# Pool step counting around the early token gathers at the start of the expert stage

A Trainium2 kernel in raw Bass, reviewed for correctness before it was run.

## The reference

~~~python
import math
import jax
import jax.numpy as jnp
from jax import lax
import numpy as np
D_MODEL = 1024
BATCH = 1
SEQ = 1024
DEPTH = 1
D_MIX = D_MODEL
GLA_WIDTH = D_MIX // 2
GLA_HEADS = 4
GLA_DV = GLA_WIDTH // GLA_HEADS
GLA_DK = GLA_DV // 2
GLA_GATE_RANK = 16
GLA_TAU = 16.0
GLA_CHUNK = 16
DIFF_WIDTH = D_MIX - GLA_WIDTH
DIFF_HEADS = 4
DIFF_DV = DIFF_WIDTH // DIFF_HEADS
DIFF_DK = DIFF_DV // 2
Q_BLOCK = 128
REL_BUCKETS = 32
REL_MAX_DIST = 128
N_GROUPS = 4
EXPERTS_PER_GROUP = 8
N_EXPERTS = N_GROUPS * EXPERTS_PER_GROUP
TOP_K = 2
D_EXPERT = 512
ROW_BLOCK = 128
EPS = 1e-6
GLA_QK = GLA_HEADS * GLA_DK
GLA_V = GLA_HEADS * GLA_DV
DIFF_QK = DIFF_HEADS * 2 * DIFF_DK
DIFF_V = DIFF_HEADS * DIFF_DV
SPLIT_SIZES = (GLA_QK, GLA_QK, GLA_V, GLA_V, GLA_GATE_RANK, DIFF_QK, DIFF_QK, DIFF_V)
IN_COLS = 2 * GLA_QK + 2 * GLA_V + GLA_GATE_RANK + 2 * DIFF_QK + DIFF_V
kernel_name = 'hybrid_gla_diffattn_hiermoe'
def _split_offsets():
    offs, acc = [], 0
    for s in SPLIT_SIZES[:-1]:
        acc += s
        offs.append(acc)
    return offs
def rms_norm(x, g):
    xf = x.astype(jnp.float32)
    y = xf * lax.rsqrt(jnp.mean(xf * xf, axis=-1, keepdims=True) + EPS)
    return (y * g.astype(jnp.float32)).astype(x.dtype)
def rel_bucket(dist):
    n = jnp.maximum(dist, 0)
    max_exact = REL_BUCKETS // 2
    large = max_exact + (jnp.log(jnp.maximum(n, max_exact).astype(jnp.float32) / max_exact)
                         / math.log(REL_MAX_DIST / max_exact) * (REL_BUCKETS - max_exact)).astype(jnp.int32)
    large = jnp.minimum(large, REL_BUCKETS - 1)
    return jnp.where(n < max_exact, n, large)
def gla_mixer(q, k, v, r, gate_lr, wa2, ba, onorm_g):
    bsz, seq, _ = q.shape
    n_chunks = seq // GLA_CHUNK
    f32 = jnp.float32
    def heads(t, d):
        return t.astype(f32).reshape(bsz, n_chunks, GLA_CHUNK, GLA_HEADS, d).transpose(0, 3, 1, 2, 4)
    log_a = jax.nn.log_sigmoid((gate_lr @ wa2 + ba).astype(f32)) / GLA_TAU
    qh = heads(q, GLA_DK) * (GLA_DK ** -0.5)
    kh = heads(k, GLA_DK)
    vh = heads(v, GLA_DV)
    b = jnp.cumsum(heads(log_a, GLA_DK), axis=3)
    causal = jnp.tril(jnp.ones((GLA_CHUNK, GLA_CHUNK), dtype=bool))
    diff = b[:, :, :, :, None, :] - b[:, :, :, None, :, :]
    decay = jnp.exp(jnp.where(causal[:, :, None], diff, -jnp.inf))
    attn = jnp.einsum('bhntk,bhnsk,bhntsk->bhnts', qh, kh, decay)
    o_intra = jnp.einsum('bhnts,bhnsv->bhntv', attn, vh)
    g_last = b[:, :, :, -1, :]
    k_dec = kh * jnp.exp(g_last[:, :, :, None, :] - b)
    d_state = jnp.einsum('bhnsk,bhnsv->nbhkv', k_dec, vh)
    def step(state, inp):
        g_n, ds_n = inp
        return jnp.exp(g_n)[..., None] * state + ds_n, state
    s0 = jnp.zeros((bsz, GLA_HEADS, GLA_DK, GLA_DV), f32)
    _, s_prev = lax.scan(step, s0, (g_last.transpose(2, 0, 1, 3), d_state))
    o_inter = jnp.einsum('bhntk,nbhkv->bhntv', qh * jnp.exp(b), s_prev)
    o = (o_intra + o_inter).transpose(0, 2, 3, 1, 4).reshape(bsz, seq, GLA_HEADS, GLA_DV)
    o = rms_norm(o, onorm_g).reshape(bsz, seq, GLA_V) * jax.nn.silu(r.astype(f32))
    return o.astype(q.dtype)
def diff_attention(q, k, v, qn_g, kn_g, lq1, lk1, lq2, lk2, subln_g, rel_bias, lambda_init):
    bsz, seq, _ = q.shape
    f32 = jnp.float32
    qh = rms_norm(q.reshape(bsz, seq, DIFF_HEADS, 2, DIFF_DK), qn_g) * (DIFF_DK ** -0.5)
    kh = rms_norm(k.reshape(bsz, seq, DIFF_HEADS, 2, DIFF_DK), kn_g)
    qh = qh.transpose(0, 2, 3, 1, 4)
    kh = kh.transpose(0, 2, 3, 1, 4)
    vh = v.reshape(bsz, seq, DIFF_HEADS, DIFF_DV).transpose(0, 2, 1, 3)
    lam = (jnp.exp(jnp.sum(lq1.astype(f32) * lk1.astype(f32)))
           - jnp.exp(jnp.sum(lq2.astype(f32) * lk2.astype(f32))) + lambda_init)
    n_blocks = seq // Q_BLOCK
    q_blocks = qh.reshape(bsz, DIFF_HEADS, 2, n_blocks, Q_BLOCK, DIFF_DK).transpose(3, 0, 1, 2, 4, 5)
    kpos = jnp.arange(seq)
    def block(args):
        qb, blk = args
        qpos = blk * Q_BLOCK + jnp.arange(Q_BLOCK)
        rel = qpos[:, None] - kpos[None, :]
        bias = rel_bias[rel_bucket(rel)].transpose(2, 0, 1).astype(f32)
        logits = jnp.einsum('bhcqd,bhckd->bhcqk', qb, kh).astype(f32) + bias[None, :, None]
        logits = jnp.where((rel >= 0)[None, None, None], logits, -jnp.inf)
        p = jax.nn.softmax(logits, axis=-1)
        w = p[:, :, 0] - lam * p[:, :, 1]
        return jnp.einsum('bhqk,bhkv->bhqv', w.astype(vh.dtype), vh)
    out = lax.map(block, (q_blocks, jnp.arange(n_blocks)))
    out = out.transpose(1, 0, 3, 2, 4).reshape(bsz, seq, DIFF_HEADS, DIFF_DV)
    out = rms_norm(out, subln_g) * (1.0 - lambda_init)
    return out.reshape(bsz, seq, DIFF_V).astype(q.dtype)
def hier_moe(x, wg, bg, we, be, w1, w3, w2):
    bsz, seq, d = x.shape
    n_tok = bsz * seq
    f32 = jnp.float32
    xt = x.reshape(n_tok, d)
    g_prob = jax.nn.softmax((xt @ wg + bg).astype(f32), axis=-1)
    g_w, g_idx = lax.top_k(g_prob, 1)
    e_logits = (xt @ we + be).astype(f32).reshape(n_tok, N_GROUPS, EXPERTS_PER_GROUP)
    e_sel = jnp.take_along_axis(e_logits, g_idx[:, :, None], axis=1)[:, 0]
    e_w, e_idx = lax.top_k(jax.nn.softmax(e_sel, axis=-1), TOP_K)
    e_w = e_w / jnp.sum(e_w, axis=-1, keepdims=True)
    weights = g_w * e_w
    expert = g_idx * EXPERTS_PER_GROUP + e_idx
    m = n_tok * TOP_K
    flat_e = expert.reshape(m)
    flat_t = jnp.arange(m, dtype=jnp.int32) // TOP_K
    flat_w = weights.reshape(m)
    order = jnp.argsort(flat_e)
    sorted_e = flat_e[order]
    counts = jnp.bincount(flat_e, length=N_EXPERTS)
    padded = (counts + ROW_BLOCK - 1) // ROW_BLOCK * ROW_BLOCK
    pad_end = jnp.cumsum(padded)
    pad_start = pad_end - padded
    start = jnp.cumsum(counts) - counts
    dest = pad_start[sorted_e] + jnp.arange(m) - start[sorted_e]
    n_blocks = -(-m // ROW_BLOCK) + N_EXPERTS
    n_rows = n_blocks * ROW_BLOCK
    row_tok = jnp.full((n_rows,), n_tok, dtype=jnp.int32).at[dest].set(flat_t[order])
    row_w = jnp.zeros((n_rows,), f32).at[dest].set(flat_w[order])
    block_expert = jnp.minimum(
        jnp.searchsorted(pad_end, jnp.arange(n_blocks) * ROW_BLOCK, side='right'), N_EXPERTS - 1)
    x_rows = jnp.concatenate([xt, jnp.zeros((1, d), xt.dtype)], axis=0)[row_tok]
    x_rows = x_rows.reshape(n_blocks, ROW_BLOCK, d)
    def expert_block(args):
        xb, e = args
        hdn = jax.nn.silu(xb @ w1[e]) * (xb @ w3[e])
        return hdn @ w2[e]
    y = lax.map(expert_block, (x_rows, block_expert)).reshape(n_rows, d)
    out = jnp.zeros((n_tok + 1, d), f32).at[row_tok].add(y.astype(f32) * row_w[:, None])[:n_tok]
    return out.astype(x.dtype).reshape(bsz, seq, d)
def setup_inputs(seed: int = 0) -> dict:
    key = jax.random.key(seed)
    ks = jax.random.split(key, 24)
    f32 = jnp.float32
    def nrm(k, shape, scale):
        return jax.random.normal(k, shape, f32) * scale
    def gain(k, shape):
        return 1.0 + nrm(k, shape, 0.02)
    L = DEPTH
    return {
        'x': nrm(ks[0], (BATCH, SEQ, D_MODEL), 1.0),
        'rel_bias': nrm(ks[1], (REL_BUCKETS, DIFF_HEADS), 0.2),
        'norm1_g': gain(ks[2], (L, D_MODEL)),
        'w_in': nrm(ks[3], (L, D_MODEL, IN_COLS), D_MODEL ** -0.5),
        'gla_wa2': nrm(ks[4], (L, GLA_GATE_RANK, GLA_QK), GLA_GATE_RANK ** -0.5),
        'gla_ba': nrm(ks[5], (L, GLA_QK), 0.01),
        'gla_onorm_g': gain(ks[6], (L, GLA_DV)),
        'diff_qnorm_g': gain(ks[7], (L, DIFF_DK)),
        'diff_knorm_g': gain(ks[8], (L, DIFF_DK)),
        'diff_lq1': nrm(ks[9], (L, DIFF_DK), 0.1),
        'diff_lk1': nrm(ks[10], (L, DIFF_DK), 0.1),
        'diff_lq2': nrm(ks[11], (L, DIFF_DK), 0.1),
        'diff_lk2': nrm(ks[12], (L, DIFF_DK), 0.1),
        'diff_subln_g': gain(ks[13], (L, DIFF_DV)),
        'w_out': nrm(ks[14], (L, D_MIX, D_MODEL), D_MIX ** -0.5),
        'norm2_g': gain(ks[15], (L, D_MODEL)),
        'moe_wg': nrm(ks[16], (L, D_MODEL, N_GROUPS), D_MODEL ** -0.5),
        'moe_bg': nrm(ks[17], (L, N_GROUPS), 0.01),
        'moe_we': nrm(ks[18], (L, D_MODEL, N_EXPERTS), D_MODEL ** -0.5),
        'moe_be': nrm(ks[19], (L, N_EXPERTS), 0.01),
        'moe_w1': nrm(ks[20], (L, N_EXPERTS, D_MODEL, D_EXPERT), D_MODEL ** -0.5),
        'moe_w3': nrm(ks[21], (L, N_EXPERTS, D_MODEL, D_EXPERT), D_MODEL ** -0.5),
        'moe_w2': nrm(ks[22], (L, N_EXPERTS, D_EXPERT, D_MODEL), D_EXPERT ** -0.5),
    }
def reference(x, rel_bias, norm1_g, w_in, gla_wa2, gla_ba, gla_onorm_g, diff_qnorm_g, diff_knorm_g,
              diff_lq1, diff_lk1, diff_lq2, diff_lk2, diff_subln_g, w_out, norm2_g,
              moe_wg, moe_bg, moe_we, moe_be, moe_w1, moe_w3, moe_w2):
    h = x
    offsets = _split_offsets()
    for l in range(DEPTH):
        xn = rms_norm(h, norm1_g[l])
        proj = xn @ w_in[l]
        gq, gk, gv, gr, glr, dq, dk, dv = jnp.split(proj, offsets, axis=-1)
        o_gla = gla_mixer(gq, gk, gv, gr, glr, gla_wa2[l], gla_ba[l], gla_onorm_g[l])
        lambda_init = 0.8 - 0.6 * math.exp(-0.3 * l)
        o_diff = diff_attention(dq, dk, dv, diff_qnorm_g[l], diff_knorm_g[l], diff_lq1[l], diff_lk1[l],
                                diff_lq2[l], diff_lk2[l], diff_subln_g[l], rel_bias, lambda_init)
        h = h + jnp.concatenate([o_gla, o_diff], axis=-1) @ w_out[l]
        h = h + hier_moe(rms_norm(h, norm2_g[l]), moe_wg[l], moe_bg[l], moe_we[l], moe_be[l],
                         moe_w1[l], moe_w3[l], moe_w2[l])
    return h
_drawn_inputs = setup_inputs
def setup_inputs(seed=0):
    import zlib
    import numpy as np
    out = dict(_drawn_inputs(seed))
    spreads = {}
    factors = {'gla_ba': 8.0,
     'gla_onorm_g': 10.887,
     'diff_knorm_g': 2.703,
     'diff_lq1': 3.679,
     'diff_lk1': 5.705,
     'diff_subln_g': 8.842,
     'moe_bg': 21.143,
     'moe_be': 13.865,
     'diff_lk2': 5.018,
     'norm2_g': 4.009}
    for name, (base, spread) in spreads.items():
        noise = np.random.default_rng([zlib.crc32(name.encode()), seed]).standard_normal(out[name].shape)
        drawn = base * np.exp(spread * noise) if base else spread * noise
        out[name] = jnp.asarray(drawn.astype(out[name].dtype))
    for name, factor in factors.items():
        out[name] = (out[name] * factor).astype(out[name].dtype)
    return out
~~~

## The kernel before

This version failed with a data race:

~~~text
RaceCondition: Single-core race (core 0)
READ(slot_rows_60) without proper synchronization with prior op WRITE(slot_rows_60) which is Pool instruction #258, but this READ is only synchronized with Pool instructions through #255.
Prior Instruction I-7367 :  PL TensorCopy wait:S[main_shared]>=8 out=[dt.bfloat16@slot_rows_60_set+1347:[[1536, 128], [6, 32]]] in=[dt.float32@main_weight_136_set:[[32, 128], [1, 32]]]  update:S[main_pool_step]++1
Current Instruction I-7369 :  PL TensorTensor wait:S[main_pool_step]>=103 out=[dt.float32@main_weight_136_set:[[32, 128], [1, 32]]] in=[dt.float32@main_weight_136_set:[[32, 128], [1, 32]], dt.bfloat16@slot_rows_60_set+1347:[[1536, 128], [6, 32]]] op=AluOpType.subtract  update:S[main_pool_step]++1
~~~

Parts that the change does not touch are left out, as marked.

~~~python
import math
from contextlib import ExitStack
import numpy as np
import concourse.bass as bass
from concourse import mybir
F32 = mybir.dt.float32
F32R = mybir.dt.float32r
BF16 = mybir.dt.bfloat16
U32 = mybir.dt.uint32
I32 = mybir.dt.int32
ALU = mybir.AluOpType
ACT = mybir.ActivationFunctionType
AX = mybir.AxisListType
P = 128
SEQ = 1024
D = 1024
T = SEQ // P
KD = D // P
HG = 4
GDK, GDV = 64, 128
HD = 4
DDK, DDV = 64, 128
GR = 16
TAU = 16.0
EPS = 1e-6
LAMBDA_INIT = 0.8 - 0.6 * math.exp(-0.3 * 0)
NG, EPG = 4, 8
NE = NG * EPG
DE = 512
KE = DE // P
NEG = -1e30
BUCKETS, MAX_DIST = 32, 128
CAP = 96
MORE = -(-SEQ // CAP) - 1
REL = 3 * P
CW = 256
CHUNKS_E, WC = 6, 2048
NROUTE = 6
NONE = 64 * P
GQ, GK, GV, GRC, GLR, DQ, DK, DV = 0, 256, 512, 1024, 1536, 1552, 2064, 2576
# ... lines 41 to 48 left out
MAP = {"dqT": 20, "dkT": 36, "dv": 52, "slot": 68, "xh": 132, "xl": 164,
       "slot_rows": 196, "place": 199, "iota_slot": 222, "counts": 222.375}
RAW_PAIRS = ((200, 104, 152), (168, 120, 136))
EXPERTS = {"w_high1": 20, "w_high2": 28, "xT_high0": 36, "xT_high1": 39, "xT_low0": 42, "xT_low1": 45, "sl": 48,
           "hd": 50, "hT_high": 52, "hT_low": 53.5, "y0": 55, "o_hT": 59, "o_xT": 60.5, "onehot0": 64, "onehot1": 65.5,
           "small": 67, "w_low1": 68, "w_low2": 76, "w_high0": 84, "w_low0": 92, "y1": 100, "xg0": 186, "xg1": 190}
END = 223.9
def mem(nc, c, stage, hold):
# ... lines 57 to 65 left out
    def ps(name, shape, dt=F32):
        return hold.enter_context(nc.psum_tensor(f"{stage}_{name}", shape, dt))
    sems = []
    def sem(name):
        sems.append(nc.alloc_semaphore(f"{stage}_{name}"))
# ... lines 71 to 76 left out
def build(nc, a):
    with ExitStack() as top:
        def keep(name, shape, dt=F32):
            return top.enter_context(nc.sbuf_tensor(name, shape, dt))
        def dram(name, shape, dt=F32):
            return nc.dram_tensor(name, shape, dt, kind="Internal").ap()
        def place(name, shape, dt=F32):
            return nc.alloc_sbuf_tensor_at(name, shape, dt, offset=int(MAP[name] * 1024))
        s = {
# ... lines 86 to 106 left out
            "raw_in": [[nc.alloc_semaphore(f"raw_in{u}{c}") for c in range(CHUNKS_E)] for u in range(2)],
        }
        with ExitStack() as c:
            tools = mem(nc, c, "main", top)
            front = stage_front(nc, a, s, tools)
            experts = stage_experts(nc, a, s, tools, front)
            with nc.Block() as block:
                @block.sync
                def _(sp):
                    front["sync"](sp)
                    experts["sync"](sp)
                @block.tensor
                def _(pe):
                    front["tensor"](pe)
                    experts["tensor"](pe)
                @block.scalar
                def _(act):
                    front["scalar"](act)
                    experts["scalar"](act)
                @block.gpsimd
                def _(pool):
                    front["gpsimd"](pool)
                    experts["gpsimd"](pool)
                @block.vector
                def _(dve):
                    front["vector"](dve)
                    experts["vector"](dve)
        with ExitStack() as c:
            experts["overflow"](mem(nc, c, "overflow", top)[2])
            nc.clear_and_free_semaphores([done for each in s["raw_in"] for done in each])
CHUNKS = [("gr", "w_in", GRC), ("dk", "w_in", DK), ("dv", "w_in", DV), ("dq", "w_in", DQ), ("gqk", "w_in", GQ),
          ("gv", "w_in", GV), ("out", "w_out", 0), ("out", "w_out", 512)]
NORMED = ("dk", "dq")
SPILLED = ("gr", "gqk", "gv")
BY_ACT = ("glr",) + SPILLED
UNITS = [(name, ch, t) for ch, (name, _, _) in list(enumerate(CHUNKS))[:6] for t in range(T)]
UNITS[T:T] = [("glr", 0, i) for i in range(2)]
UNITS[T + 4:T + 4] = [("z", 0, i) for i in range(4)]
INDEX = {(name, t): i for i, (name, _, t) in enumerate(UNITS)}
CHUNK_END = [INDEX[name, T - 1] + 1 for name, _, _ in CHUNKS[:6]]
AHEAD = INDEX["dq", 2] + 1
N = HD * T
STEPS = N + 3
# ... lines 150 to 162 left out
def stage_front(nc, a, s, tools):
# ... lines 164 to 203 left out
    RING = 3
# ... lines 205 to 216 left out
    E_B, E_MQ, E_MK, E_OFF, E_LAST = range(5)
    st = sb("st", [P, 2, 5, 2, P], kib=176)
    QD, KD_, QO, QI, KL = range(5)
# ... lines 220 to 307 left out
    placed, shared, weighed, flagged = sem("placed"), sem("shared"), sem("weighed"), sem("flagged")
    own = {"dve": 0, "pool": 0}
    def dve_then(dve, ins):
        own["dve"] += 1
        ins.then_inc(dve_step, 1)
        dve.wait_ge(dve_step, own["dve"])
    def pool_then(pool, ins):
        own["pool"] += 1
        ins.then_inc(pool_step, 1)
        pool.wait_ge(pool_step, own["pool"])
    xn_rows = s["xn2_dram"].rearrange("(t p) d -> t p d", p=P)
    h_rows = a["out"].rearrange("b (t p) d -> (b t) p d", p=P)
# ... lines 320 to 363 left out
    def shares(dve, t):
        V = nc.vector
# ... lines 366 to 373 left out
        V.scalar_tensor_tensor(out=weight[:], in0=one[:, 1, :], scalar=w[:, 1:2], in1=weight[:], op0=ALU.mult,
                               op1=ALU.add).then_inc(shared, 1)
    def total_counts():
        nc.vector.tensor_copy(counts[:, 0:NE], pc[0:1, :])
        nc.vector.tensor_reduce(counts[:, NE:NE + 1], pc[0:1, :], AX.X, ALU.max)
    def weights_of(pool, t):
        pool.wait_ge(shared, t + 1)
        pool_then(pool, nc.gpsimd.tensor_copy(rows[:, t, :, 3], weight[:]))
        pool_then(pool, nc.gpsimd.tensor_tensor(weight[:], weight[:], rows[:, t, :, 3], ALU.subtract))
        pool_then(pool, nc.gpsimd.tensor_copy(rows[:, t, :, 4], weight[:]))
        pool_then(pool, nc.gpsimd.tensor_tensor(weight[:], weight[:], rows[:, t, :, 4], ALU.subtract))
        nc.gpsimd.tensor_copy(rows[:, t, :, 5], weight[:]).then_inc(weighed, 1)
    def sync(sp):
# ... lines 387 to 772 left out
    def scalar(act):
# ... lines 774 to 851 left out
        def make_factors(n):
# ... lines 853 to 856 left out
            E = nc.scalar.activation
# ... lines 858 to 991 left out
    def gpsimd(pool):
        def q_root(i):
            m = q_number[i]
            pool.wait_ge(q_summed, m + 1)
            if m >= 2:
                pool.wait_ge(q_normed, m - 1)
            pool_then(pool, nc.gpsimd.tensor_scalar(q_rs[:, m % 2, :], q_ss[:, m % 2, :], EPS * DDK, None, ALU.add))
            nc.gpsimd.tensor_tensor(q_rs[:, m % 2, :], q_rs[:, m % 2, :], s["minus_half"][:],
                                    ALU.pow).then_inc(q_rstd, 1)
        def o_root(n):
# ... lines 1002 to 1007 left out
            pool.wait_ge(o_shifted, n + 1)
            pool_then(pool, nc.gpsimd.tensor_tensor(o_rs[:, i:i + 1], o_rs[:, i:i + 1], s["minus_half"][:, 0:1],
                                                    ALU.pow))
            nc.gpsimd.tensor_tensor(o_rs[:, i:i + 1], o_rs[:, i:i + 1], inv[:, n % 4:n % 4 + 1],
# ... lines 1012 to 1018 left out
        for t in range(T):
            pool.wait_ge(squared, t + 1)
            pool_then(pool, nc.gpsimd.tensor_scalar(rs[:, t:t + 1], ss[:, t:t + 1], 1.0 / D, EPS, ALU.mult, ALU.add))
            nc.gpsimd.tensor_tensor(rs[:, t:t + 1], rs[:, t:t + 1], s["minus_half"][:, 0:1],
                                    ALU.pow).then_inc(rstd_ready, 1)
# ... lines 1024 to 1047 left out
        def g_root(n):
            pool.wait_ge(g_summed, n + 1)
            if n >= 1:
                pool.wait_ge(gated, n)
            pool_then(pool, nc.gpsimd.tensor_scalar(g_rs[:], g_ss[:], EPS * GDV, None, ALU.add))
            nc.gpsimd.tensor_tensor(g_rs[:], g_rs[:], s["minus_half"][:, 0:HG], ALU.pow).then_inc(g_rstd, 1)
        def h_root(t):
            pool.wait_ge(h_squared, 2 * t + 2)
            pool_then(pool, nc.gpsimd.tensor_scalar(h_rs[:, t:t + 1], h_ss[:, 0, t:t + 1], h_ss[:, 1, t:t + 1],
                                                    EPS * D, ALU.add, ALU.add))
            nc.gpsimd.tensor_tensor(h_rs[:, t:t + 1], h_rs[:, t:t + 1], s["minus_half"][:, 0:1],
# ... lines 1059 to 1082 left out
        for n in range(1, T + 1):
            if n >= 2:
                flags(n - 2)
            if n == T:
                weights_of(pool, n - 2)
            h_root(n - 1)
            if n < T:
                g_root(n)
                if n >= 2:
                    weights_of(pool, n - 2)
        flags(T - 1)
    def vector(dve):
# ... lines 1095 to 1160 left out
        def maxima(n):
# ... lines 1162 to 1164 left out
            for comp in range(2):
# ... lines 1166 to 1168 left out
                nc.vector.tensor_reduce(nmax[:, n % 2, comp:comp + 1], score[comp][:, 0:nk], AX.X, ALU.max,
                                        negate=True).then_inc(max_ready[comp], 1)
        def weights(n):
            nk, i = (item(n)[1] + 1) * P, n % 2
            dve.wait_ge(exp_done[0], n + 1)
# ... lines 1174 to 1316 left out
        def position(t):
            V = nc.vector
# ... lines 1319 to 1350 left out
        nc.vector.tensor_copy(relf[:], pf[:, 0:REL]).then_inc(rel_step, 1)
        dve.wait_ge(rel_step, 1)
        nc.vector.tensor_scalar(relf[:, 1:REL], relf[:, 1:REL], relf[:, 0:1], None,
                                ALU.subtract).then_inc(rel_step, 1)
        dve.wait_ge(rel_step, 2)
        nc.vector.memset(relf[:, 0:1], 0.0)
        nc.vector.memset(relf[:, REL - P + 1:REL], NEG).then_inc(masked, 1)
        lam_part(0)
        for i in range(T, AHEAD):
            name, ch, t = UNITS[i]
            if name == "z":
                dve.wait_ge(abs_ready, t + 1)
                nc.vector.tensor_scalar(minz[:, t // 2, t % 2 * 512:t % 2 * 512 + 512], bank(i),
                                        ba[:, t // 2:t // 2 + 1], 0.0, ALU.add, ALU.min).then_inc(free_dve, 1)
                if t == 3:
                    lam_part(1)
            elif name in NORMED:
                q_sum(i)
                q_norm(i)
            elif name == "dv":
                dve.wait_ge(unit_ready, i + 1)
                nc.vector.tensor_copy(dv[:, t, :], bank(i)).then_inc(free_dve, 1)
            if i == INDEX["dk", 3]:
                dve.wait_ge(filled, 9)
                dve.wait_ge(log_step, 2)
                dve.wait_ge(free_dve, freed[INDEX["z", 3]])
                dve_then(dve, nc.vector.tensor_tensor(minz[:], minz[:], absz[:], ALU.subtract))
            if i in (INDEX["dk", 5], INDEX["dk", 6]):
                p = i - INDEX["dk", 5]
                nc.vector.tensor_tensor_scan(b[:, p, :], keepsum[:], minz[:, p, :], 0.0, ALU.mult,
                                             ALU.add).then_inc(b_ready, 1)
            if name in ("dk", "dv") and t in (2, 4):
                weight_low(ch + 1, (t - 2) // 2)
            if i == INDEX["dv", 7]:
                dve.wait_ge(turned, 1)
                for j in range(2):
                    nc.vector.tensor_copy(bias[:, 2 * j:2 * j + 2, :], score[j][:, 512:1024].rearrange(
                        "p (h x) -> p h x", h=2)).then_inc(prepared, 1)
        dve.wait_ge(prepared, 4)
        for m in range(STEPS):
            if 1 <= m < N + 1:
                weights(m - 1)
            for i in ended_in(m - 1):
                if i in q_number:
                    q_norm(i)
            if m < N:
                maxima(m)
            if m >= 3:
                norm(m - 3)
            for i in ended_in(m):
                if i in q_number:
                    q_sum(i)
            if m in split_at:
                weight_low(*split_at[m])
            if m == N - 1:
                exponents(0)
                dve_then(dve, nc.vector.memset(sc[:], 0.0))
                nc.vector.memset(state[:], 0.0).then_inc(state_ready, 1)
            if m == N:
                scale_qk(0)
            if m in (N, N + 1):
                weight_low(7, N + 1 - m)
        mask(0)
        turned_low("d", 0)
        exponents(1)
        scale_qk(1)
        carry(0)
        g_sum(0)
        g_norm(0)
        dve.wait_ge(g2_in, 16)
        dve_then(dve, nc.vector.tensor_scalar(g2[:], g2[:], D ** 0.5, None, ALU.mult))
        dve.wait_ge(router_in, 16 * (4 + KD))
        nc.vector.scalar_tensor_tensor(out=wr[:], in0=wr[:], scalar=D ** 0.5,
                                       in1=g2T[:].unsqueeze(2).to_broadcast([P, KD, NG + NE]), op0=ALU.mult,
                                       op1=ALU.mult).then_inc(prepared, 1)
        for n in range(1, T + 1):
            turned_low("g", n - 1)
            if n < T:
                mask(n)
                turned_low("d", n)
                if n + 1 < T:
                    exponents(n + 1)
            if n >= 2:
                route(n - 2)
            if n == T:
                shares(dve, n - 2)
            add(n - 1, 0)
            add(n - 1, 1)
            if n == T:
                position(n - 2)
            if n < T:
                if n + 1 < T:
                    scale_qk(n + 1)
                carry(n)
                if n >= 2:
                    position(n - 2)
            h_norm(n - 1)
            if n < T:
                g_sum(n)
                g_norm(n)
                if n >= 2:
                    shares(dve, n - 2)
            logits(n - 1)
        route(T - 1)
        last_positions()
    banks = {"pid": pm[0][:], "px": [pm[1][:], gc], "ph": [pt[:].rearrange("p j x -> p (j x)"), po[:]], "pt": pl,
             "py": acc}
    after = {"g_taken": g_taken, "state_ready": state_ready, "g_normed": g_normed, "h_squared": h_squared,
             "xn_out": xn_out, "h_out": h_out, "flagged": flagged, "weighed": weighed, "r_made": r_made, "pool_step": pool_step}
    return {"sync": sync, "tensor": tensor, "scalar": scalar, "gpsimd": gpsimd, "vector": vector, "banks": banks,
            "after": after, "shares": shares, "total_counts": total_counts, "weights": weights_of, "pool_then": pool_then}
def expert_weights(a, name, e):
    k = KE if name == "moe_w2" else KD
    return a[name][0][bass.ds(e, 1)].rearrange("a (p k) f -> (a p) k f", k=k)
def load_chunk(sp, a, s, e, u, c):
    w = expert_weights(a, ("moe_w1", "moe_w2", "moe_w3")[c // 2], e - 1 if c in (2, 3) else e)
    sp.dma_start(s["raw_pair"][u][c // 2][:, c % 2, :], w.rearrange("p (c k) f -> p c (k f)", c=2)[:, c % 2, :]) \
        .then_inc(s["raw_in"][u][c], 16)
def chunks_of(e):
    return (2, 3) if isinstance(e, int) and e == NE else (0, 1, 4, 5) if isinstance(e, int) and e == 0 \
        else range(CHUNKS_E)
def stage_experts(nc, a, s, tools, front):
    sb, ps, sem = tools
    raw, raw_in = s["raw_pair"], s["raw_in"]
    banks, after = front["banks"], front["after"]
    small = [EXPERTS["small"]]
    def at(name, shape, dt=F32):
        return sb(name, shape, dt, kib=EXPERTS[name])
    def tiny(name, shape, dt=F32):
        small[0] += 1 / 32
        return sb(name, shape, dt, kib=small[0] - 1 / 32)
    wh = [at(f"w_high{i}", [P, WC], F32R) for i in range(3)]
    wl = [at(f"w_low{i}", [P, WC], F32R) for i in range(3)]
    onehot = [at(f"onehot{u}", [P, T, CAP], BF16) for u in range(2)]
    row = [tiny(f"row{u}", [CAP, NROUTE]) for u in range(4)]
    token = [tiny(f"token{u}", [CAP, 1], U32) for u in range(2)]
    dest = [tiny(f"dest{u}", [CAP, 1], U32) for u in range(4)]
    wrow = [tiny(f"wrow{u}", [CAP, 1]) for u in range(4)]
    shifted_place = tiny("shifted_place", [P, T])
    list_start = sb("list_start", [P, MORE], kib=67.75)
    fresh = sb("fresh", [CAP, MORE], kib=67.8125)
    xg = [at(f"xg{u}", [CAP, D]) for u in range(2)]
    xTh = [at(f"xT_high{u}", [P, KD, CAP], F32R) for u in range(2)]
    xTl = [at(f"xT_low{u}", [P, KD, CAP], F32R) for u in range(2)]
    sl, hd = at("sl", [CAP, DE]), at("hd", [CAP, DE])
    hTh, hTl = at("hT_high", [P, KE, CAP], F32R), at("hT_low", [P, KE, CAP], F32R)
    y = [at(f"y{u}", [CAP, D]) for u in range(2)]
    o_xT_all, o_hT_all = at("o_xT", [P, KD, CAP]), at("o_hT", [P, KE, CAP])
    def four(bank):
        return bank.rearrange("p (j x) -> p j x", j=4)[:, :, 0:CAP]
    pid = banks["pid"][0:CAP, 0:NROUTE]
    px = [four(bank) for bank in banks["px"]]
    ph = [bank[0:CAP] for bank in banks["ph"]]
    pt = four(banks["pt"])
    py = [bank[0:CAP] for bank in banks["py"]]
    ident, rows, place, counts, iota = s["ident"], s["slot_rows"], s["place"], s["counts"], s["iota_slot"]
    class Sems:
        def __init__(self, k, sem, passed):
            self.onehot = sem(f"onehot_ready{k}")
            self.ids_mm = sem(f"ids_mm{k}")
            self.row_ready = sem(f"row_ready{k}")
            self.targets = sem(f"targets{k}")
            self.ids = sem(f"ids_ready{k}")
            self.passed = passed
            self.xg_in = [sem(f"xg_in{k}{u}") for u in range(2)]
            self.x_mm = sem(f"x_transposed{k}")
            self.silu = sem(f"silu_ready{k}")
            self.hd = sem(f"hidden_ready{k}")
            self.h_mm = sem(f"hidden_transposed{k}")
            self.y_ready = sem(f"y_ready{k}")
            self.y_out = [sem(f"y_out{k}{u}") for u in range(2)]
    def pick(q, e, n, u, src=None):
        places = place[:, bass.ds(e, 1), :].rearrange("p a t -> p (a t)") if src is None else src
        nc.vector.tensor_tensor(onehot[u][:], iota[:].unsqueeze(1).to_broadcast([P, T, CAP]),
                                places.unsqueeze(2).to_broadcast([P, T, CAP]),
                                ALU.is_equal).then_inc(q.onehot, 1)
    def ids_mm(pe, q, e, n, u):
        pe.wait_ge(q.onehot, n + 1)
        for t in range(T):
            last = nc.tensor.matmul(pid[:], onehot[u][:, t, :],
                                    rows[:, t, bass.ds(e, 1), :].rearrange("p a r -> p (a r)"),
                                    start=(t == 0), stop=(t == T - 1))
        last.then_inc(q.ids_mm, 1)
    def ids(dve, q, n, u, v):
        dve.wait_ge(q.ids_mm, n + 1)
        nc.vector.tensor_copy(row[v][:], pid[:]).then_inc(q.row_ready, 1)
        dve.wait_ge(q.row_ready, n + 1)
        nc.vector.scalar_tensor_tensor(out=token[u][:], in0=row[v][:, 0:1], scalar=row[v][:, 2:3],
                                       in1=row[v][:, 1:2], op0=ALU.add, op1=ALU.add).then_inc(q.ids, 1)
    def targets(dve, q, n, u, v):
        V = nc.vector
        V.scalar_tensor_tensor(out=wrow[v][:], in0=row[v][:, 3:4], scalar=row[v][:, 4:5],
                               in1=row[v][:, 5:6], op0=ALU.add, op1=ALU.add).then_inc(q.targets, 1)
        V.scalar_tensor_tensor(out=dest[v][:], in0=row[v][:, 0:1], scalar=0.0,
                               in1=row[v][:, 1:2], op0=ALU.add, op1=ALU.add).then_inc(q.targets, 1)
    bound = {}
    def set_bounds(pool):
        bound["x"] = pool.to_reg(SEQ - 1)
        bound["y"] = pool.to_reg(SEQ - 1)
    def gather(pool, q, ids_ready, n, u):
        pool.wait_ge(ids_ready, n + 1)
        pool.sem_inc(q.passed, 1)
        nc.gpsimd.indirect_dma_start(xg[u][:], None, s["xn2_dram"],
                                     bass.IndirectOffsetOnAxis(token[u][:, 0:1], 0),
                                     bounds_check=bound["x"], oob_is_err=False).then_inc(q.xg_in[u], 16)
    def x_transposes(pe, q, n, u, arrived):
        pe.wait_ge(q.xg_in[u], arrived)
        for g in range(2):
            for j in range(4):
                last = nc.tensor.transpose(px[g][:, j, :], xg[u][:].rearrange(
                    "p (c k) -> p k c", k=KD)[:, 4 * g + j, :], ident[0:CAP, 0:CAP])
            last.then_inc(q.x_mm, 1)
    def h_transposes(pe, q, n):
        pe.wait_ge(q.hd, n + 1)
        for j in range(KE):
            last = nc.tensor.transpose(pt[:, j, :], hd[:].rearrange("p (c k) -> p k c", k=KE)[:, j, :],
                                       ident[0:CAP, 0:CAP])
        last.then_inc(q.h_mm, 1)
    def scatter(pool, q, done, n, u, v, per_list=2):
        pool.wait_ge(done.targets, per_list * n + per_list)
        pool.wait_ge(done.y_ready, 2 * n + 2)
# ... lines 1572 to 1583 left out
    def some(n, k):
        return n >= k if isinstance(n, int) else True
    q = Sems("", sem, after["pool_step"])
    w_high, w_low = sem("w_high_ready"), sem("w_low_ready")
    chunk_used = sem("chunk_used")
# ... lines 1589 to 1641 left out
    def list_tokens(pe, e):
        pe.wait_ge(q.onehot, e + 1)
        if e == 0:
            pe.wait_ge(after["flagged"], T)
            pe.wait_ge(after["r_made"], 10)
            pe.wait_ge(after["g_taken"], T)
        else:
            pe.wait_ge(listed, e)
# ... lines 1650 to 1653 left out
    def list_weights(pe, e):
        if e == 0:
            pe.wait_ge(after["weighed"], T)
            pe.wait_ge(listed, 2)
        else:
# ... lines 1659 to 1749 left out
            dve.wait_ge(xT_high, 2 * e + g + 1)
            nc.vector.tensor_tensor(xTl[u][:, 4 * g:4 * g + 4, :], px[g][:],
                                    xTh[u][:, 4 * g:4 * g + 4, :].bitcast(F32),
                                    ALU.subtract).then_inc(xT_low, 1)
    def dve_expert(dve, e, r, j, last, tail=False):
        u = j % 2
        if some(e, 1):
            dve.wait_ge(chunk_used, number(e - 1, 5) + 1)
            hidden(dve, q, e - 1)
            if not tail:
                low(dve, e, u, 2)
            dve.wait_ge(hT_high, e)
            nc.vector.tensor_tensor(hTl[:], pt[:], hTh[:].bitcast(F32), ALU.subtract).then_inc(hT_low, 1)
            low(dve, e, u, 2 if tail else 3)
        if tail:
            return
        low(dve, e, u, 4)
        if isinstance(e, int) and e == 0:
            for k in range(2):
                list_row(dve, k)
                pick(q, k + 2, k + 2, k)
            for k in range(2):
                dve_targets(dve, k, 0, k)
            dve_x(dve, 1, 1)
            dve_ids(dve, 2, 1, 2)
            dve_targets(dve, 2, 1, 2)
        elif not (last and j >= 2):
            dve_targets(dve, e + 2, r + 1, (j + 2) % 4)
        if some(e, 1) and not (last and j == 3):
            dve_x(dve, e + 1, 1 - u)
        if not (last and j >= 1):
            dve_ids(dve, e + 3, pair(r, j, 3), (j + 3) % 4)
        low(dve, e, u, 5)
        if not (last and j == 3):
            low(dve, e + 1, 1 - u, 0)
        if not last:
            pick(q, e + 4, e + 4, u)
        if not (last and j == 3):
            low(dve, e + 1, 1 - u, 1)
        else:
            low(dve, e + 1, 1 - u, 3)
    def list_token(dve, e):
        dve.wait_ge(list_mm, e + 1)
        nc.vector.tensor_copy(row[e][:, 0:3], pid[:, 0:3]).then_inc(listed, 1)
        dve.wait_ge(listed, e + 1)
        nc.vector.scalar_tensor_tensor(out=token[e][:], in0=row[e][:, 0:1], scalar=row[e][:, 2:3],
                                       in1=row[e][:, 1:2], op0=ALU.add, op1=ALU.add).then_inc(q.ids, 1)
    def list_row(dve, e):
        dve.wait_ge(q.ids_mm, e + 1)
        nc.vector.tensor_copy(row[e][:, 3:6], pid[:, 3:6]).then_inc(q.row_ready, 1)
    def dve_ids(dve, e, r, j):
        if some(e, 2):
            dve.wait_ge(q.xg_in[j % 2], 16 * r)
        ids(dve, q, e, j % 2, j)
    def dve_targets(dve, e, r, j):
        if some(e, 4):
            dve.wait_ge(q.y_out[j % 2], 16 * (r - 1))
        targets(dve, q, e, j % 2, j)
    def pool_gather(pool, e, u):
        if some(e, 2):
            pool.wait_ge(q.x_mm, 2 * (e - 1))
        gather(pool, q, q.ids, e, u)
    def pool_expert(pool, e, r, j, last, tail=False):
        u = j % 2
        if not (tail or (last and j >= 1)):
            pool_gather(pool, e + 3, 1 - u)
        if some(e, 1):
            if some(e, 2):
                pool.wait_ge(q.y_out[u], 16 * r)
            scatter(pool, q, q, e - 1, 1 - u, (j - 1) % 4)
    def pair(r, j, d):
        return r + (j + d) // 2 - j // 2
    def over_experts(eng, expert):
        for j in range(4):
            expert(eng, j, j // 2, j, False)
        with eng.Fori(1, NE // 4 - 1) as i:
            for j in range(4):
                expert(eng, 4 * i + j, 2 * i + j // 2, j, False)
        for j in range(4):
            e = NE - 4 + j
            expert(eng, e, e // 2, j, True)
        expert(eng, NE, NE // 2, 0, True, tail=True)
    def sync(sp):
        for u in range(2):
            sp.wait_ge(q.xg_in[u], 16)
        for chunk in (2, 3, 4, 5):
            load_chunk(sp, a, s, 1, 1, chunk)
        over_experts(sp, sp_expert)
    def tensor(pe):
        for e in range(2):
            list_tokens(pe, e)
        pe.wait_ge(after["state_ready"], T + 1)
        pe_x(pe, 0, 0, 0)
        over_experts(pe, pe_expert)
    def scalar(act):
        for chunk in range(2):
            high(act, 0, 0, 0, chunk)
        act_x(act, 0, 0)
        over_experts(act, act_expert)
    def gpsimd(pool):
        set_bounds(pool)
        pool.wait_ge(after["g_normed"], T)
        pool.wait_ge(after["state_ready"], T + 1)
        for u in range(2):
            front["pool_then"](pool, nc.gpsimd.memset(xg[u][:], 0.0))
        for u in range(2):
            pool.wait_ge(after["xn_out"][u], 16 * (T // 2))
            pool.wait_ge(after["h_out"][u], 16 * (T // 2))
        for e in range(2):
            pool_gather(pool, e, e)
        front["weights"](pool, T - 1)
        pool_gather(pool, 2, 0)
        over_experts(pool, pool_expert)
        for u in range(2):
            pool.wait_ge(q.y_out[u], 16 * (NE // 2))
    def vector(dve):
        dve.wait_ge(after["h_squared"], 2 * T)
        for e in range(2):
            pick(q, e, e, e)
        for e in range(2):
            list_token(dve, e)
        for chunk in range(2):
            low(dve, 0, 0, chunk)
        dve_x(dve, 0, 0)
        front["shares"](dve, T - 1)
        front["total_counts"]()
        over_experts(dve, dve_expert)
    def overflow(sem):
        o = Sems("o", sem, sem("pool_passed"))
        turn, starts, shift = sem("turn"), sem("starts"), sem("shifted")
        o_w_in = [sem(f"ow_in{c}") for c in range(3)]
        o_xT, o_gated, o_hT, o_down = sem("oxT_ready"), sem("ogated"), sem("ohT_ready"), sem("oy_product")
        class moved:
            passed, xg_in, y_out = o.passed, [sem("oxg_moved")], [sem("oy_moved")]
        def items(eng, item, skip):
            most = eng.value_load(counts[0:1, NE:NE + 1], min_val=0, max_val=SEQ)
            with eng.If(most > CAP):
                with eng.Fori(0, NE) as e:
                    count = eng.value_load(counts[0:1, bass.ds(e, 1)], min_val=0, max_val=SEQ)
                    with eng.Fori(0, MORE) as k:
                        n = MORE * e + k
                        with eng.If(count > CAP * (k + 1)):
                            item(eng, e, k, n)
                        with eng.Else():
                            skip(eng, n)
                        eng.nop()
                    eng.nop()
                eng.nop()
            eng.nop()
        def back_to_zero(pool, which):
            pool.dma_reset(range(which.num, which.num + 1))
            pool.sem_clear(which)
        def own(eng, n, *counted):
            if n is not None:
                eng.wait_ge(turn, n + 1)
            for which, amount in counted:
                eng.sem_inc(which, amount)
        with ExitStack() as b:
            block = b.enter_context(nc.Block())
            @block.sync
            def _(sp):
                def item(sp, e, k, n):
                    sp.wait_ge(turn, n + 1)
                    for c, name in enumerate(("moe_w1", "moe_w2", "moe_w3")):
                        sp.dma_start(raw[0][c][:], expert_weights(a, name, e).rearrange(
                            "p (c k) f -> p c (k f)", c=2)).then_inc(o_w_in[c], 16)
                items(sp, item, lambda eng, n: own(eng, n, *((w_in, 16) for w_in in o_w_in)))
            @block.tensor
            def _(pe):
                def item(pe, e, k, n):
                    ids_mm(pe, o, e, n, 0)
                    x_transposes(pe, o, n, 0, n + 1)
                    pe.wait_ge(o_xT, 2 * n + 2)
                    for m in range(2):
                        pe.wait_ge(o_w_in[2 * m], 16 * (n + 1))
                        for kx in range(KD):
                            last = nc.tensor.matmul(ph[m][:], o_xT_all[:, kx, :], raw[0][2 * m][:, kx // 4, :]
                                                    .rearrange("p (k f) -> p k f", f=DE)[:, kx % 4, :],
                                                    start=(kx == 0), stop=(kx == KD - 1))
                        last.then_inc(o_gated, 1)
                    h_transposes(pe, o, n)
                    pe.wait_ge(o_w_in[1], 16 * (n + 1))
                    pe.wait_ge(o_hT, n + 1)
                    for g in range(2):
                        for kx in range(KE):
                            last = nc.tensor.matmul(py[g][:], o_hT_all[:, kx, :], raw[0][1][:, kx // 2, :].rearrange(
                                "p (k f) -> p k f", f=D)[:, kx % 2, g * 512:g * 512 + 512],
                                start=(kx == 0), stop=(kx == KE - 1))
                    last.then_inc(o_down, 1)
                items(pe, item, lambda eng, n: own(eng, n, (o.ids_mm, 1), (o.x_mm, 2), (o_gated, 2), (o.h_mm, 1),
                                                   (o_down, 1)))
            @block.scalar
            def _(act):
                def item(act, e, k, n):
                    for g in range(2):
                        act.wait_ge(o.x_mm, 2 * n + g + 1)
                        nc.scalar.copy(o_xT_all[:, 4 * g:4 * g + 4, :], px[g][:]).then_inc(o_xT, 1)
                    act.wait_ge(o_gated, 2 * n + 1)
                    silu(act, o)
                    act.wait_ge(o_down, n + 1)
                    for g in range(2):
                        weighted(act, o, g, 0, 0)
                items(act, item, lambda eng, n: own(eng, n, (o_xT, 2), (o.silu, 1), (o.y_ready, 2)))
            @block.gpsimd
            def _(pool):
                def item(pool, e, k, n):
                    gather(pool, moved, o.ids, n, 0)
                    pool.wait_ge(moved.xg_in[0], 16)
                    back_to_zero(pool, moved.xg_in[0])
                    pool.sem_inc(o.xg_in[0], 1)
                    scatter(pool, moved, o, n, 0, 0, per_list=3)
                    pool.wait_ge(moved.y_out[0], 16)
                    back_to_zero(pool, moved.y_out[0])
                    pool.sem_inc(turn, 1)
                set_bounds(pool)
                pool.sem_inc(turn, 1)
                items(pool, item, lambda eng, n: own(eng, None, (o.xg_in[0], 1), (turn, 1)))
            @block.vector
            def _(dve):
                for k in range(MORE):
                    last = nc.vector.memset(list_start[:, k:k + 1], float(min(CAP * (k + 1), SEQ - CAP)))
# ... lines 1971 to 1975 left out
                def item(dve, e, k, n):
# ... lines 1977 to 1990 left out
                    nc.vector.tensor_copy(o_hT_all[:], pt[:]).then_inc(o_hT, 1)
                items(dve, item, lambda eng, n: own(eng, n, (shift, 1), (o.onehot, 1), (o.row_ready, 1), (o.ids, 1), (o.targets, 3),
                                                    (o.hd, 1), (o_hT, 1)))
    return {"sync": sync, "tensor": tensor, "scalar": scalar, "gpsimd": gpsimd, "vector": vector,
            "overflow": overflow}
INPUTS = ["x", "rel_bias", "norm1_g", "w_in", "gla_wa2", "gla_ba", "gla_onorm_g", "diff_qnorm_g",
          "diff_knorm_g", "diff_lq1", "diff_lk1", "diff_lq2", "diff_lk2", "diff_subln_g", "w_out", "norm2_g",
          "moe_wg", "moe_bg", "moe_we", "moe_be", "moe_w1", "moe_w3", "moe_w2"]
def kernel(**inputs):
# ... lines 2000 to 2004 left out
    a = {n[3:]: nc.dram_tensor(n, v.shape, mybir.dt.from_np(v.dtype), kind="ExternalInput").ap()
         for n, v in arrays.items()}
    a["out"] = nc.dram_tensor("out", (1, SEQ, D), F32, kind="ExternalOutput").ap()
# ... lines 2008 to 2011 left out
~~~

## The change

The first two token gathers are issued before the last routing weights are split into bf16 parts, so that expert input loading starts early. Each gather also raises the Pool step semaphore that `pool_then` uses to order Pool's own instructions. The change exports the shared `own` counter and adds one to it for each early gather. The waits inside `weights_of` then ask for the value that includes those increments.

~~~diff
--- before.py
+++ after.py
@@ -1457,9 +1457,9 @@
              "py": acc}
     after = {"g_taken": g_taken, "state_ready": state_ready, "g_normed": g_normed, "h_squared": h_squared,
              "xn_out": xn_out, "h_out": h_out, "flagged": flagged, "weighed": weighed, "r_made": r_made, "pool_step": pool_step}
     return {"sync": sync, "tensor": tensor, "scalar": scalar, "gpsimd": gpsimd, "vector": vector, "banks": banks,
-            "after": after, "shares": shares, "total_counts": total_counts, "weights": weights_of, "pool_then": pool_then}
+            "after": after, "shares": shares, "total_counts": total_counts, "weights": weights_of, "pool_then": pool_then, "own": own}
 def expert_weights(a, name, e):
     k = KE if name == "moe_w2" else KD
     return a[name][0][bass.ds(e, 1)].rearrange("a (p k) f -> (a p) k f", k=k)
 def load_chunk(sp, a, s, e, u, c):
@@ -1856,8 +1856,9 @@
             pool.wait_ge(after["xn_out"][u], 16 * (T // 2))
             pool.wait_ge(after["h_out"][u], 16 * (T // 2))
         for e in range(2):
             pool_gather(pool, e, e)
+            front["own"]["pool"] += 1
         front["weights"](pool, T - 1)
         pool_gather(pool, 2, 0)
         over_experts(pool, pool_expert)
         for u in range(2):
~~~

## The check

The check is the build for the chip, then a run in the instruction-level simulator with its race detector on. The run must end, and the outputs must be finite and agree with the reference within bounds. The ways it can end:

A. it passes
B. a data race: two accesses to the same memory (SBUF, PSUM or DRAM) that nothing orders, a PSUM bank conflict among them
C. a semaphore race: a wait that different increments can meet, or an increment or clear that is not ordered with a wait and can change what the wait sees
D. deadlock or hang: instructions wait on each other for ever, whether the build finds the cycle, the simulator stops, or the run times out
E. NaN or inf turns up in an output or on the way
F. wrong values: finite, but they differ from the reference by more than the check allows
G. a read of memory that was never written or still holds another tile's data, or an access out of bounds
H. the build refuses the kernel: no space, an operand or instruction that the hardware rules do not allow, or a check of the builder such as low-precision accumulation
I. the chip stops the program with an error

## The review, before the run

**The reported fault.** `q = Sems("", sem, after["pool_step"])` makes `q.passed` the same semaphore as `pool_step`, and `gather` runs `pool.sem_inc(q.passed, 1)`.
- In the old version the first copy in `weights_of` is number 103 in `own`. The two gathers had already added 2, so `>=103` was met by the first gather's increment.
- Now `own` is 102 after the `xg` memsets and 104 after the loop. The copy makes it 105, and `>=105` needs 102 + 2 + 1, so that copy must have completed. The next three `pool_then` calls ask for 106, 107 and 108. Safe.

**Later Pool increments.** `pool_gather(pool, 2, 0)` and the gathers in `pool_expert` still raise `pool_step` uncounted. No `pool_then` is visible after `weights_of(T - 1)` in the main block, and overflow uses `pool_passed`. All visible increments come from Pool, and every earlier `pool_then` increment was waited for before the next `sem_inc`, so a semaphore race is unlikely.

**Order of tracing.** `own["pool"]` changes only in the Pool body. The front's Pool code is traced before the experts', and the additions sit outside `Fori`. Safe.

**Deadlock.**
- Gathers 0 and 1 need `q.ids` 1 and 2 from `list_token`, which does not need the weights.
- `weights_of(T-1)` needs `shared` 8, issued by DVE before `over_experts`. The old failure shows `shared>=8` being reached.
- PE's `list_weights(0)` needs `weighed` 8, which Pool now gives. No cycle seen.

**Gather buffers.** The `xg` memsets are waited for before the gathers. Gather 2 reuses `xg[0]` after `x_mm >= 2`. `token[0]` is rewritten only after `xg_in[0] >= 16`. Safe.

**Slot rows.** Pool writes columns 3 to 5 of tile 7 after both token lists are read, since the gathers waited on `q.ids`. PE's weight listing waits for `weighed`. Safe in the lines shown.

**First DVE expert trip.** The old run stopped before reaching this code. For e = 0, DVE issues:
1. `list_row(0)`, then `pick(2)`
2. `list_row(1)`, then `pick(3)`
3. `targets(0)`, then `targets(1)`

`list_row` ends with `nc.vector.tensor_copy(row[e][:, 3:6], pid[:, 3:6]).then_inc(q.row_ready, 1)` and no wait follows. `targets` reads `row[v][:, 3:4]`, `row[v][:, 4:5]` and `row[v][:, 5:6]`, and contains no wait. `dve_targets` waits only when `some(e, 4)` holds, which is false for 0 and 1.

- `row[0]` is probably covered. `list_row(1)` waits for `ids_mm >= 2`, and PE must wait for the first copy before it overwrites `pid`. That wait lies in lines not shown.
- `row[1]` is not covered. Its copy brings `row_ready` to 2. Then come `pick(3)`, two instructions of `targets(0)`, and the read of `row[1]`. DVE makes no wait in that stretch. The next wait on `row_ready` is `>= 3`, inside `dve_ids(2)`, after the read.

The sibling paths do wait: `ids` has `dve.wait_ge(q.row_ready, n + 1)` and `list_token` has `dve.wait_ge(listed, e + 1)`. The Trainium skill's VectorE page says the pipeline drain between DVE instructions does not make a same-engine read-after-write safe, though one intervening op hid the effect on the chip. The detector's earlier message counts what semaphores prove, and it fired on two instructions of one engine. Three intervening instructions carry no such proof.

**Counts.** `list_row` gives `row_ready` 1 and 2, and `ids(2)` makes 3. `targets` adds 2 per expert, matching `per_list=2`. Safe.

**Numerics, shapes, build.** The change adds no instruction, and the split of the weights into three bf16 parts is unchanged.

**Least trusted place:** `list_row(1)` followed by `targets(1)` on `row[1][:, 3:6]`, with no wait for `row_ready >= 2`. The edit does not touch it, but the run should now reach it.

A 0.20, B 0.64, C 0.03, D 0.04, E 0.01, F 0.04, G 0.02, H 0.01, I 0.01

Forecast: B

## The result

The version failed with a data race.

~~~text
RaceCondition: Single-core race (core 0)
READ(main_row1_175) without proper synchronization with prior op WRITE(main_row1_175) which is DVE instruction #821, but this READ is only synchronized with DVE instructions through #819.
Prior Instruction I-9222 : DVE TensorCopy wait:S[main_ids_mm]>=2 out=[dt.float32@main_row1_175_set+3:[[6, 96], [1, 3]]] in=[dt.float32@main_pm0_set+3:[[512, 96], [1, 3]]]  update:S[main_row_ready]++1
Current Instruction I-9226 : DVE TensorScalarPtr out=[dt.float32@main_wrow1_185_set:[[1, 96], [1, 1]]] in=[dt.float32@main_row1_175_set+3:[[6, 96], [1, 1]], dt.float32@main_row1_175_set+4:[[6, 96], [1, 1]], dt.float32@main_row1_175_set+5:[[6, 96], [1, 1]]] op0=AluOpType.add reverse0=False op1=AluOpType.add reverse1=False apply_transpose=False is_tensor_scalar_addr=False is_scalar_tensor_tensor=True is_tensor_tensor_scan=False negate_second_output=False  update:S[main_targets]++1
~~~

## The repair

A later version passed the same check. Against the failing version:

~~~diff
--- before.py
+++ after.py
@@ -1762,18 +1762,19 @@
             nc.vector.tensor_tensor(hTl[:], pt[:], hTh[:].bitcast(F32), ALU.subtract).then_inc(hT_low, 1)
             low(dve, e, u, 2 if tail else 3)
         if tail:
             return
         low(dve, e, u, 4)
         if isinstance(e, int) and e == 0:
             for k in range(2):
                 list_row(dve, k)
                 pick(q, k + 2, k + 2, k)
+            dve.wait_ge(q.row_ready, 2)
             for k in range(2):
                 dve_targets(dve, k, 0, k)
             dve_x(dve, 1, 1)
             dve_ids(dve, 2, 1, 2)
             dve_targets(dve, 2, 1, 2)
         elif not (last and j >= 2):
             dve_targets(dve, e + 2, r + 1, (j + 2) % 4)
         if some(e, 1) and not (last and j == 3):
             dve_x(dve, e + 1, 1 - u)
~~~

## Why

**The fault.** On the first expert trip (`e == 0`) DVE copies the weight columns of the first two rows. It then adds those columns up with no wait on the second copy. The writer is in `list_row`: `nc.vector.tensor_copy(row[e][:, 3:6], pid[:, 3:6]).then_inc(q.row_ready, 1)`. The reader is in `targets`: `in0=row[v][:, 3:4], scalar=row[v][:, 4:5]`, with `in1=row[v][:, 5:6]`. `targets` contains no wait, and the only one in `dve_targets` is behind `if some(e, 4):`, which is false for 0 and 1.

**Matching the message.** The order on DVE is:
1. `list_row(0)` copy
2. `pick(2)`
3. `list_row(1)` copy
4. `pick(3)`
5. `targets(0)`, two instructions
6. `targets(1)`, first instruction

The prior instruction, I-9222, writes `main_row1` from element 3 after `main_ids_mm` reaches 2, so it is the copy of `list_row(1)`. Four places later comes the first instruction of `targets(1)`. I-9226 is four later as well, writes `main_wrow1` and reads elements 3, 4 and 5 of `main_row1`.

With #821 as the copy of `list_row(1)`, #820 is `pick(2)` and #819 is the copy of `list_row(0)`. The detector holds DVE synchronised through #819 only. So the first copy is known to be complete and the second is not. That fits a PE wait on the first copy before PE overwrites `pid`, seen by DVE through `ids_mm >= 2`. That PE wait lies in lines left out, so the route is an inference. It would also explain why the read of `row0` in `targets(0)` was not reported.

The second copy brings `row_ready` to 2, but DVE does not wait on that semaphore before the read. The next such wait is the `>= 3` in `ids`, reached through `dve_ids(dve, 2, 1, 2)`, which comes after both `targets` calls.

**Relation to the change.** The reviewed edit touches none of these lines; the race was already in the older text. In the old run the failing instruction was in `weights_of` for the last tile, before its increment of `weighed`. PE's `list_weights(0)` waits for `weighed` to reach `T`. The edit makes the Pool count include the two early increments. With it in place the Pool race is not the one reported, and the passing version keeps it.

**The repair.** Its one line is `dve.wait_ge(q.row_ready, 2)` after the loop of `list_row` and `pick`. In the lines shown, only the two `list_row` copies raise `q.row_ready` before that point, once each; the next increment, in `ids` for expert 2, comes later on the same engine. A value of 2 therefore means both copies have completed. The line adds a real order between write and read, so it cures the race. It cannot hang by itself, since both copies stand before it in DVE's queue. No other line is part of the repair.

**Not settled.** The evidence does not show whether the read would have returned stale values. Waiting at other places, for example inside `list_row`, was not run.

## On a chip

Harm on a chip is possible in principle but not shown here. The Trainium skill's VectorE page says that the drain between Vector instructions does not make a same-engine read-after-write safe, yet it also measured that one intervening Vector instruction removed the stale read, and here three stand between. On that evidence the sums would probably be right, though no semaphore guarantees it.

## The review in hindsight

The review named the cause, the tensor and the letter. The deciding step was to carry on past the repaired Pool wait into code that the old run could not have finished, and to list DVE's instructions of the first trip in order: "`row[1]` is not covered. Its copy brings `row_ready` to 2."

It told `row[0]` from `row[1]` correctly. It took the first copy as probably ordered through PE and `ids_mm >= 2`, and the message's "through #819" agrees, because #819 counts out as the copy of `list_row(0)`.

It compared `list_row` with its siblings `ids` and `list_token`, which both wait after the copy. It did not let the three intervening instructions stand as proof of order, having seen the earlier message count only what semaphores prove. The arithmetic on `own` (102, 104, 105) also holds, and the passing version keeps that edit. No real flaw is visible in it.

## What to carry to other kernels

When a change cures one reported race, go on to the code that the stopped run could not complete, since an older race may wait there. For each producer split off from a helper, check that the wait in the original helper (here the `row_ready` wait in `ids`) still stands before the consumer. Instructions in between on the same engine did not count as order for the race detector in this run. An indirect order through another engine may cover the earlier buffers of a loop and leave the last one bare.
